# A change to a kernel

A Trainium2 kernel in raw Bass. Each change is traced through the code before it is run; then its result is given, and at the end why.

## The inputs

From the reference program:

~~~python
D_MODEL = 1024
BATCH = 1
SEQ = 1024
DEPTH = 2
GRID_W = 64
CTX_LEN = 256
CHUNK = 64
LN_EPS = 1e-5
GLA_WIDTH = D_MODEL // 2
GLA_HEADS = 4
GLA_DV = GLA_WIDTH // GLA_HEADS
GLA_DK = GLA_DV // 2
GLA_GATE_RANK = 16
GLA_GATE_NORM = 16.0
GLA_SIZES = (GLA_HEADS * GLA_DK, GLA_HEADS * GLA_DK, GLA_WIDTH, GLA_WIDTH, GLA_GATE_RANK, GLA_GATE_RANK)
GLA_COLS = sum(GLA_SIZES)
RWKV_WIDTH = D_MODEL // 2
RWKV_HEAD_DIM = 64
RWKV_HEADS = RWKV_WIDTH // RWKV_HEAD_DIM
RWKV_DECAY_RANK = 64
RWKV_ICLR_RANK = 64
RWKV_DECAY_SCALE = 0.6065306597
RWKV_GN_EPS = 64e-5
RWKV_SIZES = (RWKV_WIDTH, RWKV_WIDTH, RWKV_WIDTH, RWKV_WIDTH, RWKV_DECAY_RANK, RWKV_DECAY_RANK, RWKV_ICLR_RANK, RWKV_ICLR_RANK)
RWKV_COLS = sum(RWKV_SIZES)
EVEN_IN = GLA_COLS + RWKV_COLS
EVEN_OUT = GLA_WIDTH + RWKV_WIDTH
MLSTM_INNER = 2 * D_MODEL
MLSTM_HEADS = 4
MLSTM_DH = MLSTM_INNER // MLSTM_HEADS
QKV_BLOCK = 4
CONV_K = 3
kernel_name = 'hybrid_gla_rwkv7_mlstm_prefix_flow_block'
~~~

The reference program's inputs, by name, type and shape:

~~~text
x: float32 [1, 1024, 1024]
c: float32 [1, 1024]
ctx: float32 [1, 256, 1024]
c_ctx: float32 [1024]
mod_w: float32 [2, 1024, 3072]
mod_b: float32 [2, 3072]
ln_g: float32 [2, 1024]
ln_b: float32 [2, 1024]
e_w_in: float32 [1, 1024, 3872]
e_w_out: float32 [1, 1024, 1024]
gla_wa2_f: float32 [1, 16, 256]
gla_ba_f: float32 [1, 256]
gla_wa2_b: float32 [1, 16, 256]
gla_ba_b: float32 [1, 256]
gla_norm_g: float32 [1, 128]
rwkv_mu: float32 [1, 2304]
rwkv_w0_f: float32 [1, 512]
rwkv_ww2_f: float32 [1, 64, 512]
rwkv_w0_b: float32 [1, 512]
rwkv_ww2_b: float32 [1, 64, 512]
rwkv_a0_f: float32 [1, 512]
rwkv_wa2_f: float32 [1, 64, 512]
rwkv_a0_b: float32 [1, 512]
rwkv_wa2_b: float32 [1, 64, 512]
rwkv_k_k: float32 [1, 512]
rwkv_k_a: float32 [1, 512]
rwkv_r_k: float32 [1, 512]
rwkv_gn_g: float32 [1, 512]
rwkv_gn_b: float32 [1, 512]
o_w_in: float32 [1, 1024, 4096]
o_w_out: float32 [1, 2048, 1024]
ml_conv_w: float32 [1, 3, 3, 1, 2048]
ml_conv_b: float32 [1, 2048]
ml_wq: float32 [1, 512, 4, 4]
ml_wk: float32 [1, 512, 4, 4]
ml_wv: float32 [1, 512, 4, 4]
ml_wi_f: float32 [1, 6144, 4]
ml_bi_f: float32 [1, 4]
ml_wf_f: float32 [1, 6144, 4]
ml_bf_f: float32 [1, 4]
ml_wi_b: float32 [1, 6144, 4]
ml_bi_b: float32 [1, 4]
ml_wf_b: float32 [1, 6144, 4]
ml_bf_b: float32 [1, 4]
ml_norm_g: float32 [1, 2048]
ml_skip: float32 [1, 2048]
~~~

## The kernel

This version passes the check below. Parts that the changes do not touch are left out, as marked.

~~~python
from itertools import count as count_from
from contextlib import ExitStack, contextmanager
import numpy as np
import concourse.bass as bass
from concourse import mybir
F32 = mybir.dt.float32
F32R = mybir.dt.float32r
I32 = mybir.dt.int32
ALU = mybir.AluOpType
ACT = mybir.ActivationFunctionType
P = 128
D = 1024
CTX = 256
SEQ = 1024
T = CTX + SEQ
KT = D // P
GRID_W = 64
ROWS = SEQ // GRID_W
CH = 128
NCH = T // CH
CTXCH = CTX // CH
PIECES = [(0, 512), (512, 512), (1024, 256)]
EPS_LN = 1e-5
# ... lines 24 to 33 left out
HEADS1 = 4
DH = 512
ORDER = [list(range(NCH)), list(range(CTXCH - 1, -1, -1)) + list(range(NCH - 1, CTXCH - 1, -1))]
# ... lines 37 to 60 left out
    at, n = {}, 0
    for k, v in constants().items():
        at[k] = (n, n + v.shape[1])
# ... lines 64 to 86 left out
    def add(self, ins):
        ins.then_inc(self.sem, 1)
        self.n += 1
        return ins
    def wait(self):
        self.eng.wait_ge(self.sem, self.n)
    def publish(self, ins, sem, value):
        ins.then_inc(sem, 1)
        self.eng.wait_ge(sem, value)
    def link(self, ins):
        self.add(ins)
        self.wait()
# ... lines 99 to 103 left out
NPAIR = len(PAIR_PARAMS)
# ... lines 105 to 109 left out
TILE_PARAMS = 12
GROUPS4 = 4
GCOLS = 3 * D // GROUPS4
# ... lines 113 to 123 left out
        last = pe.transpose(G.PS[:, bank + i // 4, (i % 4) * P:(i % 4 + 1) * P], modrow[:, i * P:(i + 1) * P], G.c("ident"))
    return last
def mod_columns(dve, G, bank, layer):
    src = G.PS[:, bank:bank + 2, :].rearrange("p a b -> p (a b)")[:, 0:GCOLS].rearrange("p (i g r) -> p g i r", g=GROUPS4, r=32)
# ... lines 128 to 130 left out
    g, at, n, _ = GATE_PIECES[piece]
# ... lines 132 to 138 left out
def front_phase(nc, A, G, xnat, hi, lo, w, wlr, win):
    with ExitStack() as ctx:
        def sb(n, s):
            return ctx.enter_context(nc.sbuf_tensor(n, s, F32))
# ... lines 143 to 146 left out
    PS = G.PS
# ... lines 148 to 320 left out
    PS = G.PS
# ... lines 322 to 365 left out
def project_split(pe, PS, bank, wh, wl, hh, hl, pieces, at=0):
# ... lines 367 to 373 left out
def flat(PS, bank, rows=P, n=T):
# ... lines 375 to 381 left out
    W = GRID_W
# ... lines 383 to 387 left out
def shift_mix(dve, step, raw, out, keep, mus, done=None, value=0):
    for n in range(SHIFT_OPS):
        ins = shift_op(dve, n, raw, out, keep, mus)
# ... lines 391 to 395 left out
LRT = T // GROUPS4
# ... lines 397 to 423 left out
    PS = G.PS
# ... lines 425 to 533 left out
            step = Steps(dve, s["step"])
# ... lines 535 to 544 left out
def project_phase(nc, A, G, xnat, hi, lo, LW, LA):
    win = A.p["e_w_in"][0].rearrange("(k p) n -> p k n", p=P)
    with ExitStack() as ctx:
        def sb(n, s, t=F32):
            return ctx.enter_context(nc.sbuf_tensor(n, s, t))
# ... lines 550 to 553 left out
        wh = [sb(f"w_in0_hi{i}", [P, KT, P], F32R) for i in range(2)]
        wl = [sb(f"w_in0_lo{i}", [P, KT, P], F32R) for i in range(2)]
        outs = sb("p_out", [P, OUTS0, T])
        with nc.sbuf_tensor("w_v_hi", [P, KT, 4 * P], F32R) as wvh, nc.sbuf_tensor("w_v_lo", [P, KT, 4 * P], F32R) as wvl:
# ... lines 558 to 561 left out
        sg, aa, rt, kt, (K, R, kk, khs) = bufs[0:2], bufs[2:4], bufs[4:6], bufs[6:8], bufs[8:12]
        wab = sb("w_pair_lr", [P, 2, P])
        PL = sb("PL", [P, 2, NCH])
        half, ka1 = sb("half", [P, 2]), sb("ka1", [P, 4])
        mus, keep = sb("mix_mus", [P, 18, 4]), sb("mix_keep", [P, 18])
        blk = sb("blocks_out", [P, NCH, 2, 32])
        PS = G.PS
# ... lines 569 to 585 left out
        last = len(TILES0) - 1
# ... lines 587 to 744 left out
                def high(n):
                    if n >= 2:
                        act.wait_ge(w_in[n % 2], 16 * (n // 2))
                        act.wait_ge(s["prod"], n - 1)
                    act.activation(wh[n % 2][:], w[:, n % 2], ACT.Copy).then_inc(s["hi_ok"], 1)
# ... lines 750 to 814 left out
                step = Steps(dve, s["step"])
# ... lines 816 to 827 left out
                def link(ins):
                    prep_step.link(ins)
                def decay(p, d):
                    dve.wait_ge(s["by_act"], BY_ACT.index((f"a{d}", p, 2)) + 1)
                    if p:
                        dve.wait_ge(st[d], 64 * p)
                    for c in range(NCH):
                        t = slice(c * CH, c * CH + CH)
                        o, x = (rt[d][:, t], sg[d][:, t]) if d == 0 else (rt[d][:, t][:, ::-1], sg[d][:, t][:, ::-1])
                        prep_step.add(dve.tensor_tensor_scan(o, G.c("ones"), x, 0.0, ALU.mult, ALU.add))
                    prep_step.wait()
                    dve.tensor_tensor(sg[d], rt[d], sg[d], ALU.subtract).then_inc(s["c_ok"], 1)
# ... lines 840 to 928 left out
def rwkv_units(nc, A, G):
    with ExitStack() as ctx:
        def sb(n, s):
            return ctx.enter_context(nc.sbuf_tensor(n, s, F32))
# ... lines 933 to 936 left out
        G.cst_rwkv = sb("cst_rwkv", [P, G.ends[4] - G.ends[3]])
        U, Ut, tmp = sb("blocks", [P, 32, 32]), sb("blocks_t", [P, 32, 32]), sb("block_tmp", [P, 256])
        XQ, XE = sb("inv_first", [P, NCH, 64]), sb("inv_other", [P, NCH, 32])
# ... lines 940 to 943 left out
        S = sb("S_rwkv", [P, 2, NCH, 64])
        bonus, sG = sb("bonus_in", [P, T]), sb("sG_in", [P, T])
        PL, cols = sb("PL_all", [P, 4, 2, NCH]), sb("pair_cols_all", [P, 4, NPAIR])
        eps = sb("eps_gn", [P, 1])
        PS = G.PS
# ... lines 949 to 958 left out
        def part(c, at, d=0, n=P):
            return C[:, c, at + P * d:at + P * d + n]
        def diag(d, n, k, j):
            return N[block32(k), 0, d, slots(n), :, block32(j)]
# ... lines 963 to 1440 left out
                step = Steps(dve, s["step"])
# ... lines 1442 to 1577 left out
def gla_units(nc, A, G):
    with ExitStack() as ctx:
        def sb(n, s):
            return ctx.enter_context(nc.sbuf_tensor(n, s, F32))
# ... lines 1582 to 1587 left out
        KN, S = sb("gla_KN", [P, NCH, P]), sb("S_gla", [P, NCH, P])
# ... lines 1589 to 1591 left out
        eps = sb("eps_gla", [P, 1])
        PS = G.PS
# ... lines 1594 to 1612 left out
        def slot(d, c):
            return 8 * d + c if c < 8 else 8 + 2 * d + c
# ... lines 1615 to 1632 left out
        with phase(nc, sems) as (block, s):
# ... lines 1634 to 1911 left out
                def evict(h, i):
                    t, m = piece(i)
                    act.wait_ge(s["o_ps"], 3 * h + i + 1)
                    if h >= 2:
                        act.wait_ge(stored[h % 2], 16 * (h // 2))
                    act.activation(o[:, h % 2, t], PS[:, state_bank(h) + i, 0:m], ACT.Copy).then_inc(s["o_sb"], 1)
                    act.wait_ge(s["o_sb"], 3 * h + i + 1)
                    if h >= 2:
                        act.wait_ge(s["y_ok"], h - 1)
                    act.activation(sq[:, h % 2, t], o[:, h % 2, t], ACT.Square).then_inc(s["squared"], 1)
# ... lines 1922 to 1983 left out
            def _(dve):
                step = Steps(dve, s["step"])
# ... lines 1986 to 2007 left out
                def merge(h, lv):
                    dve.wait_ge(s["scored"], level_scored(h, lv))
                    if lv == 0:
                        dve.wait_ge(s["base_sb"], h + 1)
                        dve.wait_ge(s["bl_zero"], 4)
                    else:
                        dve.wait_ge(s["merged"], NF * h + lv)
                    dve.copy_predicated(BL[:, h % 2],
                                        G.c(f"parted{LEVELS[lv]}").bitcast(I32)[:, None, :].broadcast_to([P, 2 * NCH, BLK]),
                                        flat(PS, 0).rearrange("p (c t) -> p c t", t=BLK)).then_inc(s["merged"], 1)
# ... lines 2018 to 2038 left out
                def finish(h):
                    for i, t in enumerate([slice(0, T)] if h < GLA_HEADS - 1 else [piece(i)[0] for i in range(3)]):
                        dve.wait_ge(s["root"], h + i + 1)
                        step.link(dve.scalar_tensor_tensor(o[:, h % 2, t], o[:, h % 2, t], G.vc[:, V_GNG:V_GNG + 1], sq[:, h % 2, t], ALU.mult, ALU.mult))
                        dve.wait_ge(sg_in[h % 2], 16 * (h // 2 + 1))
                        dve.tensor_tensor(o[:, h % 2, t], o[:, h % 2, t], sG[:, h % 2, t], ALU.mult).then_inc(s["y_ok"], 1)
# ... lines 2045 to 2074 left out
def out0_phase(nc, A, G, w_out, x_of, xnew, extra):
    with ExitStack() as ctx:
        def sb(n, s, t=F32):
            return ctx.enter_context(nc.sbuf_tensor(f"{n}0", s, t))
        w, y = G.w_next, G.y_next
        wh, wl = sb("w_out_hi", [P, KT, D], F32R), sb("w_out_lo", [P, KT, D], F32R)
# ... lines 2081 to 2084 left out
        st = sb("stats", [P, 2, 2, 6])
        mv, rstd = sb("mean_var", [P, 2, 2]), sb("rstd", [P, 2, 2])
        eps = sb("eps_ln", [P, 1])
        PS = G.PS
# ... lines 2089 to 2093 left out
        with phase(nc, sems) as (block, s):
            w_in, t_in = [s["w_in0"], s["w_in1"]], [s["t_in0"], s["t_in1"]]
            y_in, x_in = [s[f"y_in{i}"] for i in range(4)], [s["x_in0"], s["x_in1"], s["x_in2"]]
# ... lines 2097 to 2102 left out
            def _(sp):
# ... lines 2104 to 2116 left out
                def finish(n):
                    sp.wait_ge(s["added"], n + 1)
                    sp.dma_start(A.x1_d[n], xnew[:, n]).then_inc(s["stored"], 16)
                    if n + 3 < NCH:
                        sp.wait_ge(s["summed"], n + 1)
                        sp.dma_start(x[:, n % 3], x_of(n + 3)).then_inc(x_in[n % 3], 16)
# ... lines 2123 to 2176 left out
                step = Steps(dve, s["step"])
# ... lines 2178 to 2188 left out
                    step.publish(dve.scalar_tensor_tensor(rn, x[:, n % 3], ALPHA, rn, ALU.mult, ALU.add), s["summed"], n + 1)
# ... lines 2190 to 2215 left out
            def _(act):
                def high(u):
                    act.wait_ge(t_in[u % 2], 16 * (u // 2 + 1))
                    slot_used(act, u)
                    act.activation(whole(yh, u), whole(y, u), ACT.Copy).then_inc(s["th_ok"], 1)
                def root(n):
# ... lines 2222 to 2255 left out
def out_phase(nc, A, G, layer, yT_d, w_out, n_k, tiles, x_of, xnew, store, extra=None):
    with ExitStack() as ctx:
        def sb(n, s, t=F32):
            return ctx.enter_context(nc.sbuf_tensor(f"{n}{layer}", s, t))
        w = sb("w_out", [P, 2, D])
        wh, wl = sb("w_out_hi", [P, n_k, D], F32R), sb("w_out_lo", [P, n_k, D], F32R)
# ... lines 2262 to 2267 left out
        st = sb("stats", [P, 2, 2, 6])
        mv, rstd = sb("mean_var", [P, 2, 2]), sb("rstd", [P, 2, 2])
        eps = sb("eps_ln", [P, 1])
        PS = G.PS
# ... lines 2272 to 2279 left out
        with phase(nc, sems) as (block, s):
            stored, w_in = [s["stored0"], s["stored1"]], [s["w_in0"], s["w_in1"]]
            y_in, x_in = [s["y_in0"], s["y_in1"], s["y_in2"]], [s["x_in0"], s["x_in1"], s["x_in2"]]
            def split(i):
                return (s["yl_ok"], i + 1) if i < n_k else (s["yl_late"], i + 1 - n_k)
            def low(eng, g, k):
# ... lines 2286 to 2293 left out
            def _(sp):
# ... lines 2295 to 2301 left out
                def finish(n):
                    sp.wait_ge(s["added"], n + 1)
                    sp.dma_start(store(tiles[n]), xnew[:, n % ring]).then_inc(stored[n % 2], 16)
                    if n + 3 < len(tiles):
                        sp.wait_ge(s["summed"], n + 1)
                        sp.dma_start(x[:, n % 3], x_of(tiles[n + 3])).then_inc(x_in[n % 3], 16)
# ... lines 2308 to 2354 left out
                step = Steps(dve, s["step"])
# ... lines 2356 to 2369 left out
                    step.publish(dve.scalar_tensor_tensor(rn, x[:, n % 3], ALPHA, rn, ALU.mult, ALU.add), s["summed"], n + 1)
# ... lines 2371 to 2393 left out
            def _(act):
                def high(g, k):
                    i = g * n_k + k
                    m = groups[g] * P
                    if g == 0:
                        act.wait_ge(w_in[k % 2], 16 * (k // 2 + 1))
                        act.activation(wh[:, k], w[:, k % 2], ACT.Copy).then_inc(s["wh_ok"], 1)
                    act.wait_ge(y_in[i % YRING], 16 * (i // YRING + 1))
                    if i >= YRING:
                        act.wait_ge(s["used"], i - YRING + 1)
                        act.wait_ge(*split(i - YRING))
                    act.activation(yh[:, i % YRING, 0:m], y[:, i % YRING, 0:m], ACT.Copy).then_inc(s["yh_ok"], 1)
                def root(n):
# ... lines 2407 to 2435 left out
def mlstm_inputs(nc, A, G, B):
    TILES = NT1
    with ExitStack() as ctx:
        def sb(n, s, t=F32):
            return ctx.enter_context(nc.sbuf_tensor(n, s, t))
# ... lines 2441 to 2447 left out
        wh = [sb(f"w_in1_hi{i}", [P, 2, KT, P], F32R) for i in range(2)]
        wl = [sb(f"w_in1_lo{i}", [P, 2, KT, P], F32R) for i in range(2)]
        cols, wqkv, wg = B.cols, B.wqkv, B.wg
# ... lines 2451 to 2455 left out
        PS = G.PS
# ... lines 2457 to 2460 left out
        def high_part(eng, i, src=None):
            return eng.activation(wh[i][:], w[:, i] if src is None else src, ACT.Copy)
        def low_part(eng, i, src=None):
# ... lines 2464 to 2474 left out
        with phase(nc, sems) as (block, s):
# ... lines 2476 to 2584 left out
            def _(act):
                def high(t):
                    act.wait_ge(w_in[t % 2], 32 * ((t + 1) // 2))
                    if t >= 2:
                        act.wait_ge(s["z_ps"], t - 1)
                        act.wait_ge(s["lo_ok"], t - 1)
                    high_part(act, t % 2).then_inc(s["hi_ok"], 1)
# ... lines 2592 to 2658 left out
            def _(dve):
                step = Steps(dve, s["step"])
# ... lines 2661 to 2685 left out
                for t in range(TILES):
# ... lines 2687 to 2691 left out
                    col = [cols[:, t, j:j + 1] for j in range(TILE_PARAMS)]
# ... lines 2693 to 2695 left out
                    for tap in range(1, 9):
# ... lines 2697 to 2699 left out
                        ins = dve.scalar_tensor_tensor(lat, padl[:, a:a + ROWS, b:b + GRID_W], col[tap], lat, ALU.mult, ALU.add)
# ... lines 2701 to 2708 left out
                    for h in range(2):
                        dve.wait_ge(s["qh_ok"], 2 * t + h + 1)
                        c = slice(512 * h, 512 * h + 512)
                        dve.scalar_tensor_tensor(q[:, 1, c], PS[:, 3 + h, :], QSCALE, q[:, 0, c].bitcast(F32), ALU.mult, ALU.subtract).then_inc(s["ql_ok"], 1)
                    dve.wait_ge(s["gate_ps"], t + 1)
                    if t:
                        dve.wait_ge(s["gate_sb"], t)
                    dve.tensor_tensor(B.gates[:], PS[:, 5, 0:LRT], B.gates[:], ALU.add).then_inc(s["gate_sb"], 1)
# ... lines 2717 to 2730 stand in the diff
    with ExitStack() as ctx:
        def sb(n, s, t=F32):
            return ctx.enter_context(nc.sbuf_tensor(n, s, t))
# ... lines 2734 to 2750 stand in the diff
        def carve(t, pattern, i):
            return t[:].rearrange(pattern)[:, i * T:(i + 1) * T]
        gx, gl, gF = (carve(H, "p a b -> p (a b)", i) for i in range(3))
# ... lines 2754 to 2766 stand in the diff
                eng.dma_start(Mrow[:].rearrange("p d t -> p (d t)"),
                              B.M_d[h:h + 1].rearrange("o d t -> o (d t)").broadcast_to([P, 2 * SEQ])).then_inc(s["row_in"], 16)
            @block.sync
            def _(sp):
                def load_k(h, g):
                    if h:
                        sp.wait_ge(s["scored"], NG * (PAIRS1 * h - 1) + g + 1)
                    t = slice(2 * g * CH, 2 * g * CH + 2 * CH)
                    for dst, src in ((KH, B.kh_d), (KL, B.kl_d)):
                        sp.dma_start(dst[:, :, t].bitcast(F32), src[h * 4:h * 4 + 4, :, t].rearrange("k p t -> p k t")).then_inc(k_in[g], 16)
                def load_q(m):
                    if m >= 2:
                        sp.wait_ge(s["scored"], NG * (m - 1))
# ... lines 2780 to 2788 left out
                def load_skip(u):
# ... lines 2790 to 2792 left out
                    sp.dma_start(sz[:], half_rows(B.sz_d, u)).then_inc(s["z_in"], 16)
# ... lines 2794 to 2800 left out
                for g in range(EARLY, NG):
                    load_k(0, g)
                for d, rows in enumerate((gM[0:4], gl[64:68])):
                    sp.wait_ge(s["rows_ok"], d + 1)
# ... lines 2805 to 2810 stand in the diff
                sp.wait_ge(s["gturned"], 1)
                load_skip(0)
                for h in range(HEADS1):
                    m = PAIRS1 * h
                    load_q(m + 2)
                    if h + 1 < HEADS1:
                        sp.wait_ge(s["v_lo"], 4 * (h + 1))
# ... lines 2818 to 2832 left out
            def _(pe):
# ... lines 2834 to 2845 left out
                def scores(m, gs, turns):
                    h = m // PAIRS1
                    pe.wait_ge(q_in[m % 2], 32 * (m // 2 + 1))
                    for g in gs:
# ... lines 2850 to 2856 left out
                        for jj in range(2):
                            j = 2 * g + jj
                            out = PS[:, 4 + x % 4, jj * PQ:jj * PQ + PQ]
                            for kt in range(4):
# ... lines 2861 to 2863 left out
                                last = pe.matmul(out, kl, QH[:, m % 2, kt], start=False, stop=(kt == 3))
                        last.then_inc(s["scored"], 1)
                def turn(h, half, scored):
                    pe.wait_ge(s["weighted"], NG * scored)
                    pe.wait_ge(s["normed"], TQ * h + 4 * half + 4)
                    for kt in range(4):
# ... lines 2870 to 2893 stand in the diff
                gate_columns()
                scores(0, range(EARLY, NG), turns)
# ... lines 2896 to 2901 stand in the diff
                    if m + 1 < PAIRS:
                        scores(m + 1, range(EARLY, NG), turns)
                    values(2 * m + 1)
                    if i == 2:
# ... lines 2906 to 2908 left out
                        turn(h - 1, 1, m + 2)
                        turns += 1
                turn(HEADS1 - 1, 1, PAIRS)
            @block.scalar
# ... lines 2913 to 2953 stand in the diff
                gstep.link(act.activation(gl, gl, ACT.Exp, scale=-1.0))
                act.activation(gl, gl, ACT.Ln, bias=G.c("ones")[:, 0:1]).then_inc(s["l_ok"], 1)
                act.activation(rs[:, 0, 1:2], G.c("ones")[:, 0:1], ACT.Exp)
# ... lines 2957 to 2979 stand in the diff
                pool.memset(gm, 0.0).then_inc(s["zero"], 1)
                low_values(pool, 0)
                for n in range(STEPS):
                    pool.wait_ge(s["w_hi"], n + 1)
                    if n >= 2:
# ... lines 2985 to 2991 stand in the diff
                gstep = Steps(dve, s["gstep"])
                def gates():
                    low, back = slice(0, 64), slice(64, 128)
                    both = slice(0, 68)
                    gstep.add(dve.tensor_scalar(gx[low].rearrange("p (g n) -> p g n", n=LRT), PS[low, 0:GROUPS4, 0:LRT], bias[low], None, ALU.add))
                    gstep.add(dve.tensor_scalar(gx[back, 0:CTX], PS[back, 0, CTX - 1::-1], bias[back], None, ALU.add))
                    for g in range(GROUPS4 - 1, 0, -1):
# ... lines 2999 to 3007 stand in the diff
                    dve.wait_ge(s["zero"], 1)
                    for d in range(2):
                        f = slice(64 * d + 32, 64 * d + 36)
                        gstep.add(dve.scalar_tensor_tensor(gm[64 * d:64 * d + 4], gx[f], 0.0, gl[f], ALU.min, ALU.subtract))
                    gstep.wait()
                    gstep.link(dve.tensor_tensor_scan(gF[both], G.c("ones")[both, 0:1].broadcast_to([68, T]), gm[both], 0.0, ALU.mult, ALU.add))
                    gstep.publish(dve.tensor_tensor(ga[both], gx[both], gF[both], ALU.subtract), s["a_ok"], 1)
                    gstep.publish(dve.tensor_tensor_scan(gM[both], ga[both], ga[both], -3e38, ALU.max, ALU.max), s["rows_ok"], 1)
                    gstep.publish(dve.tensor_copy(gl[64:68, CTX:], gM[64:68, BACK[1]]), s["rows_ok"], 2)
# ... lines 3017 to 3019 left out
                def gate_columns():
                    for j, first in ((0, 0), (1, CTXCH)):
                        dve.wait_ge(s["gturned"], j + 1)
                        src = PS[:, 2 * j:2 * j + 2, 0:NCH * HEADS1].rearrange("p d (c h) -> p d c h", h=HEADS1)
                        dve.tensor_copy(cols[:, :, first:, :, j], src[:, :, first:]).then_inc(s["cols_ok"], 1)
                def diag(n):
                    h, i = n // TQ, n % TQ
                    if n >= 2:
                        dve.wait_ge(s["d_ok"], n - 1)
                    if i == 0:
                        dve.wait_ge(s["row_in"], 16 * (h + 1))
                    for d in range(2):
                        dve.tensor_tensor(dg[:, n % 2, d], Mrow[:, d, i * P:(i + 1) * P], G.c("neg")[:, d * P:(d + 1) * P],
                                          ALU.subtract).then_inc(s["diag_ok"], 1)
                def skip(u):
                    if u == 0:
                        dve.wait_ge(s["pcol_in"], 16)
                    dve.wait_ge(s["x_in"], 16 * (u + 1))
                    for kt in range(4):
                        dve.tensor_scalar(sx[:, kt], sx[:, kt], pcol[:, 4 * (u // 2) + kt, 11:12], None, ALU.mult).then_inc(s["skip_ok"], 1)
                def weigh(m, g, a):
                    n, x = 2 * m + a, NG * m + g
                    c = n % TQ + CTXCH
                    dve.wait_ge(s["d_ok"], n + 1)
                    dve.wait_ge(s["scored"], x + 1)
# ... lines 3045 to 3053 stand in the diff
                        for g in gs:
                            last = weigh(m, g, a)
                            if a == 1:
# ... lines 3057 to 3095 stand in the diff
                    dve.wait_ge(s["skip_ok"], 8 * h + 4 * half + 4)
                    for kt in range(4):
                        dve.wait_ge(s["turned"], 8 * h + 4 * half + kt + 1)
                        dve.scalar_tensor_tensor(sx[:, kt], PS[:, 4 + kt, :], pcol[:, 4 * h + kt, 10:11], sx[:, kt],
                                                 ALU.mult, ALU.add).then_inc(s["y_half"], 1)
                def finish(h, half):
                    dve.wait_ge(s["z_in"], 16 * (2 * h + half + 1))
                    for kt in range(4):
                        dve.wait_ge(s["y_half"], 8 * h + 4 * half + kt + 1)
                        dve.tensor_tensor(sx[:, kt], sx[:, kt], sz[:, kt], ALU.mult).then_inc(s["y_ok"], 1)
                gates()
                gate_columns()
                diag(0)
                diag(1)
                weigh_groups(0, range(EARLY))
# ... lines 3111 to 3141 stand in the diff
                finish(HEADS1 - 1, 1)
def build(nc, inputs, out):
    A = Names()
    A.p = inputs
    A.x, A.ctx, A.mod_w, A.consts = inputs["x"], inputs["ctx"], inputs["mod_w"], inputs["consts"]
    def scratch(name, shape):
        return nc.dram_tensor(name, shape, F32, kind="Internal").ap()
# ... lines 3149 to 3159 left out
    at, ends = const_layout()
    with ExitStack() as ctx:
        def sb(n, s):
            return ctx.enter_context(nc.sbuf_tensor(n, s, F32))
        G = Names()
        G.count = 0
        G.PS = ctx.enter_context(nc.psum_tensor("PS", [P, 8, 512], F32))
        G.ends = ends
        G.cst = sb("cst", [P, ends[0]])
# ... lines 3169 to 3179 left out
        G.c = const
        G.vc = sb("vc", [P, P])
        G.modc = sb("modc", [P, 2, 16, 2])
        ahead = ExitStack()
        with ExitStack() as early:
            G.cst_pair = early.enter_context(nc.sbuf_tensor("cst_pair", [P, G.ends[3] - G.ends[2]], F32))
            with nc.sbuf_tensor("LW", [P, T], F32) as LW, nc.sbuf_tensor("LA", [P, T], F32) as LA:
                with nc.sbuf_tensor("cond", [P, KT, 32], F32) as G.cond, nc.sbuf_tensor("xnat", [P, NCH, D], F32) as xnat:
                    with nc.sbuf_tensor("h0_hi", [P, KT, T], F32R) as hi, nc.sbuf_tensor("h0_lo", [P, KT, T], F32R) as lo:
# ... lines 3189 to 3193 left out
            G.y_out = early.enter_context(nc.semaphore("y_out"))
            rwkv_units(nc, A, G)
            G.w_next = ahead.enter_context(nc.sbuf_tensor("w_out0", [P, 2, D], F32, side="right"))
            G.y_next = ahead.enter_context(nc.sbuf_tensor("y_in0", [P, 4, 4 * P], F32, side="right"))
            gla_units(nc, A, G)
# ... lines 3199 to 3206 stand in the diff
                if part == 0:
                    eng.dma_start(B.cols[:], A.cols1_d.rearrange("i p j -> p i j")).then_inc(sem, 16)
                    eng.dma_start(G.cst_late[:], A.consts[:, G.ends[0]:G.ends[1]]).then_inc(sem, 16)
                if part == 1:
# ... lines 3211 to 3227 left out
        with nc.sbuf_tensor("xlast", [P, 2, D], F32) as xlast:
            out_phase(nc, A, G, 1, B.y_d, A.p["o_w_out"][0], NT1, list(range(CTXCH, NCH)), lambda t: A.x1_d[t], xlast,
                      lambda t: out[0, (t - CTXCH) * P:(t - CTXCH + 1) * P, :])
def layer1_inputs(nc, A, G, B, scratch):
    B.qh_d, B.ql_d = (scratch(n, (NT1, P, SEQ)) for n in ("qh_d", "ql_d"))
    B.kh_d, B.kl_d = (scratch(n, (NT1, P, T)) for n in ("kh_d", "kl_d"))
    B.xc_d = scratch("xc_d", (NT1, P, SEQ))
# ... lines 3235 to 3241 stand in the diff
        @block.sync
        def _(sp):
            for dst, a, b in pieces:
                sp.dma_start(dst[:], A.consts[:, a:b]).then_inc(s["in_ok"], 16)
# ... lines 3246 to 3266 left out
~~~

## The check

Each version is built for the chip and then run in the instruction-level simulator with its race detector on. The run must end, and the outputs must be finite and agree with the reference within bounds. A version can fail by a data race, a semaphore race, a deadlock, NaN or inf, wrong values, a read of memory that it has not written, or a refusal by the build. The simulator fills memory that was never written with NaN and refuses most reads of bytes that still belong to an earlier tile.

## Change 1, to the kernel above

~~~diff
--- before.py
+++ after.py
@@ -2717,14 +2717,25 @@
 TQ = SEQ // P
 PAIRS1 = TQ // 2
 PQ = 2 * P
-VCOL = [0, P, 2 * P + 2, 3 * P + 2]
 SEEN = NCH + CTXCH + 1
 def mlstm_heads(nc, A, G, B):
     def uses(d, c):
         return [j for j in range(NCH) if j < CTXCH or (j <= c if d == 0 else j >= c)]
     def slot(d, c, j):
-        return j if d == 0 else c + 1 + (j if j < CTXCH else CTXCH + j - c)
+        both = [0, 1, c]
+        if j in both:
+            return both.index(j) + NCH * d
+        return j + 1 if d == 0 else j
+    def span(d, c):
+        return slice(0, c + 1) if d == 0 else slice(c + 1, SEEN)
+    def minor(c):
+        return 0 if c < NCH // 2 + 1 else 1
+    def merged_at(c):
+        return 3 if minor(c) == 0 else 0
+    def merged_slot(c, j):
+        return slot(1 - minor(c) if j in (0, 1, c) else (0 if j < c else 1), c, j) - merged_at(c)
     NG = NCH // 2
+    AX = mybir.AxisListType.X
     EARLY = 3
     STEPS, PAIRS = HEADS1 * TQ, HEADS1 * PAIRS1
     BACK = [slice(CTX - 1, None, -1), slice(T - 1, CTX - 1, -1)]
@@ -2734,17 +2745,18 @@
         QH, QL = (sb(n, [P, 2, 4, PQ], F32R) for n in ("Q_hi", "Q_lo"))
         KH, KL = (sb(n, [P, 4, T], F32R) for n in ("K_hi", "K_lo"))
         vraw = sb("v_raw", [P, 4, NCH, P])
-        VH, VL = sb("V_hi", [P, NCH, 4 * P + 2], F32R), sb("V_lo", [P, NCH, 4 * P + 2], F32R)
+        VH, VL = sb("V_hi", [P, NCH, 4 * P], F32R), sb("V_lo", [P, NCH, 4 * P], F32R)
         cols, floor = sb("head_cols", [P, 2, NCH, HEADS1, 2]), sb("floor", [P, 2, NCH, HEADS1])
         pcol = sb("head_params", [P, NT1, TILE_PARAMS])
         Mrow = sb("M_row", [P, 2, SEQ])
         sx, sz = sb("sx_in", [P, 4, SEQ // 2]), sb("sz_in", [P, 4, SEQ // 2])
-        W = sb("weights", [P, 2, SEEN, P])
-        WH = [sb(f"weights_hi{i}", [P, SEEN, P], F32R) for i in range(2)]
-        WL = [sb(f"weights_lo{i}", [P, SEEN, P], F32R) for i in range(2)]
+        W = sb("weights", [P, 3, SEEN, P])
+        WH = [sb(f"weights_hi{i}", [P, NCH, P], F32R) for i in range(2)]
+        WL = [sb(f"weights_lo{i}", [P, NCH, P], F32R) for i in range(2)]
+        sums, least = sb("weight_sums", [P, 2, 2, P]), sb("least", [P, 2, 2, P])
         dg = sb("diag_arg", [P, 2, 2, P])
         H = sb("H", [P, TQ, DH])
-        den = sb("den", [P, 2, 2])
+        den = sb("den", [P, TQ])
         st, mv, rs = sb("h_stats", [P, 2, 6]), sb("h_mv", [P, TQ, 2]), sb("h_rstd", [P, 2, TQ])
         eps, bias = sb("eps_h", [P, 1]), B.bias
         PS = G.PS
@@ -2754,13 +2766,14 @@
         ga, gM = (t[:].rearrange("p a b -> p (a b)")[:, 0:T] for t in (sx, sz))
         gm = carve(W, "p a b c -> p (a b c)", 0)
         sems = ("zero x_ok l_ok a_ok ga_ok rows_ok gturned cols_ok m_st pcol_in floor_ok gstep gact_step "
-                "row_in k_in0 k_in1 k_in2 k_in3 k_in4 q_in0 q_in1 v_in x_in z_in v_hi v_lo w_hi w_lo scored weighted even_done d_ok diag_ok av_ps av_sb mean_ok root normed "
+                "f_ok f_st least_in0 least_in1 summed den_ps merged h_ok spread row_in k_in0 k_in1 k_in2 k_in3 k_in4 q_in0 q_in1 v_in x_in z_in v_hi v_lo w_hi w_lo scored weighted even_done d_ok diag_ok av_ps av_sb mean_ok root normed "
                 "turned skip_ok y_half y_ok step stored")
         with phase(nc, sems) as (block, s):
+            least_in = [s["least_in0"], s["least_in1"]]
             k_in, q_in = [s[f"k_in{g}"] for g in range(NG)], [s["q_in0"], s["q_in1"]]
             def low_values(eng, h):
                 for kt in range(4):
-                    q = slice(VCOL[kt], VCOL[kt] + P)
+                    q = slice(kt * P, kt * P + P)
                     eng.wait_ge(s["v_hi"], 4 * h + kt + 1)
                     eng.tensor_tensor(VL[:, :, q], vraw[:, kt], VH[:, :, q].bitcast(F32), ALU.subtract).then_inc(s["v_lo"], 1)
             def rows_in(eng, h):
@@ -2805,6 +2818,9 @@
                     sp.dma_start(B.M_d[:, d], rows[:, CTX:]).then_inc(s["m_st"], 16)
                 sp.wait_ge(s["m_st"], 32)
                 rows_in(sp, 0)
+                sp.wait_ge(s["f_ok"], 2)
+                for d in range(2):
+                    sp.dma_start(B.F_d[:, d], gl[64 * d + 32:64 * d + 36, CTX:]).then_inc(s["f_st"], 16)
                 load_q(1)
                 sp.dma_start(pcol[:], A.cols1_d.rearrange("k p j -> p k j")).then_inc(s["pcol_in"], 16)
                 sp.wait_ge(s["rows_ok"], 3)
@@ -2870,24 +2886,31 @@
                         for i in range(4):
                             last = pe.transpose(PS[:, 4 + kt, i * P:(i + 1) * P], H[:, 4 * half + i, kt * P:(kt + 1) * P], G.c("ident"))
                         last.then_inc(s["turned"], 1)
+                def den_sums(n):
+                    c = n % TQ + CTXCH
+                    pe.wait_ge(s["summed"], n + 1)
+                    if n >= 2:
+                        pe.wait_ge(s["merged"], n - 1)
+                    pe.matmul(PS[:, 2 + n % 2, 0:2 * P], G.c("ones"), sums[:, n % 2].rearrange("p d t -> p (d t)"), start=True, stop=True)
+                    pe.matmul(PS[:, 2 + n % 2, 2 * P:2 * P + 1], sums[:, n % 2, 1 - minor(c)], G.c("ones")[:, 0:1],
+                              start=True, stop=True).then_inc(s["den_ps"], 1)
                 def values(n):
                     h, i = n // TQ, n % TQ
+                    c = i + CTXCH
                     pe.wait_ge(s["w_hi"], n + 1)
                     pe.wait_ge(s["w_lo"], n + 1)
                     if i == 0:
                         pe.wait_ge(s["v_hi"], 4 * (h + 1))
                         pe.wait_ge(s["v_lo"], 4 * (h + 1))
-                    if n:
-                        pe.wait_ge(s["av_sb"], n)
-                    for d in range(2):
-                        seen = uses(d, i + CTXCH)
-                        for j in seen:
-                            wh, wl = (x[n % 2][:, slot(d, i + CTXCH, j)] for x in (WH, WL))
-                            for half, q in enumerate((slice(0, 2 * P + 2), slice(2 * P + 2, 4 * P + 2))):
-                                out = PS[:, 2 * d + half, 0:q.stop - q.start]
-                                pe.matmul(out, wh, VH[:, j, q], start=(j == seen[0]), stop=False)
-                                pe.matmul(out, wh, VL[:, j, q], start=False, stop=False)
-                                last = pe.matmul(out, wl, VH[:, j, q], start=False, stop=(j == seen[-1]))
+                    if n >= 2:
+                        pe.wait_ge(s["av_sb"], n - 1)
+                        pe.wait_ge(s["h_ok"], n - 1)
+                    for j in range(NCH):
+                        wh, wl = (x[n % 2][:, merged_slot(c, j)] for x in (WH, WL))
+                        out = PS[:, n % 2, :]
+                        pe.matmul(out, wh, VH[:, j], start=(j == 0), stop=False)
+                        pe.matmul(out, wh, VL[:, j], start=False, stop=False)
+                        last = pe.matmul(out, wl, VH[:, j], start=False, stop=(j == NCH - 1))
                     last.then_inc(s["av_ps"], 1)
                 turns = 0
                 scores(0, range(EARLY), turns)
@@ -2896,6 +2919,8 @@
                 pe.wait_ge(s["cols_ok"], 2)
                 for m in range(PAIRS):
                     h, i = m // PAIRS1, m % PAIRS1
+                    den_sums(2 * m)
+                    den_sums(2 * m + 1)
                     if m + 1 < PAIRS:
                         scores(m + 1, range(EARLY), turns)
                     values(2 * m)
@@ -2913,41 +2938,50 @@
             def _(act):
                 gstep = Steps(act, s["gact_step"])
                 def root(h, half):
-                    act.wait_ge(s["mean_ok"], TQ * h + 4 * half + 4)
+                    act.wait_ge(s["spread"], 2 * h + half + 1)
                     t = slice(4 * half, 4 * half + 4)
-                    act.activation(rs[:, 0, t], mv[:, t, 1], ACT.Sqrt, bias=eps[:]).then_inc(s["root"], 1)
+                    act.activation(rs[:, 0, t], mv[:, t, 1], ACT.Sqrt).then_inc(s["root"], 1)
                 def decay(n):
                     h, i = n // TQ, n % TQ
                     c = i + CTXCH
-                    if n >= 2:
-                        act.wait_ge(s["w_lo"], n - 1)
+                    if n >= 3:
+                        act.wait_ge(s["w_lo"], n - 2)
                     if i == 0:
                         act.wait_ge(s["row_in"], 16 * (h + 1))
                     act.wait_ge(s["diag_ok"], 2 * n + 2)
                     for d in range(2):
                         for j in uses(d, c):
                             arg = dg[:, n % 2, d] if j == c else Mrow[:, d, i * P:(i + 1) * P]
-                            last = act.activation(W[:, n % 2, slot(d, c, j)], arg, ACT.Exp, bias=cols[:, d, j, h, 0:1], scale=-1.0)
+                            last = act.activation(W[:, n % 3, slot(d, c, j)], arg, ACT.Exp, bias=cols[:, d, j, h, 0:1], scale=-1.0)
                     last.then_inc(s["d_ok"], 1)
                     if i == TQ - 1 and h + 1 < HEADS1:
                         act.wait_ge(s["d_ok"], n + 1)
                         rows_in(act, h + 1)
+                def least_rows(n):
+                    h, i = n // TQ, n % TQ
+                    act.dma_start(least[:, n % 2], B.F_d[h:h + 1, :, i * P:(i + 1) * P].broadcast_to([P, 2, P])).then_inc(least_in[n % 2], 16)
                 def high(n):
-                    if n % 2 == 0:
-                        act.wait_ge(s["even_done"], n // 2 + 1)
-                    else:
-                        act.wait_ge(s["weighted"], NG * (n // 2 + 1))
+                    at = merged_at(n % TQ + CTXCH)
+                    act.wait_ge(s["merged"], n + 1)
                     if n >= 2:
                         act.wait_ge(s["av_ps"], n - 1)
                         act.wait_ge(s["w_lo"], n - 1)
-                    act.activation(WH[n % 2][:], W[:, n % 2], ACT.Copy).then_inc(s["w_hi"], 1)
+                    act.activation(WH[n % 2][:], W[:, n % 3, at:at + NCH], ACT.Copy).then_inc(s["w_hi"], 1)
+                    if n + 2 < STEPS:
+                        least_rows(n + 2)
+                def evict(n):
+                    h, i = n // TQ, n % TQ
+                    act.wait_ge(s["av_ps"], n + 1)
+                    if h and i % 4 == 0:
+                        act.wait_ge(s["turned"], 8 * (h - 1) + i + 4)
+                    act.activation(H[:, i], PS[:, n % 2, :], ACT.Copy).then_inc(s["h_ok"], 1)
                 def values(h):
                     act.wait_ge(s["v_in"], 64 * (h + 1))
                     if h:
                         act.wait_ge(s["av_ps"], TQ * h)
                         act.wait_ge(s["v_lo"], 4 * h)
                     for kt in range(4):
-                        act.activation(VH[:, :, VCOL[kt]:VCOL[kt] + P], vraw[:, kt], ACT.Copy).then_inc(s["v_hi"], 1)
+                        act.activation(VH[:, :, kt * P:kt * P + P], vraw[:, kt], ACT.Copy).then_inc(s["v_hi"], 1)
                 act.activation(rs[:, 0, 0:1], G.c("ones")[:, 0:1], ACT.Exp)
                 act.wait_ge(s["x_ok"], 1)
                 gstep.link(act.activation(gl, gx, ACT.Abs))
@@ -2957,23 +2991,33 @@
                 act.wait_ge(s["a_ok"], 1)
                 for t, u in ((slice(0, CTX), BACK[0]), (slice(CTX, T), BACK[1])):
                     act.activation(gx[64:68, t], ga[64:68, u], ACT.Copy).then_inc(s["ga_ok"], 1)
+                act.wait_ge(s["rows_ok"], 3)
+                for d in range(2):
+                    q = slice(64 * d + 32, 64 * d + 36)
+                    act.activation(gl[q, CTX:], gx[q, CTX:], ACT.Exp).then_inc(s["f_ok"], 1)
                 values(0)
                 act.wait_ge(s["cols_ok"], 1)
                 decay(0)
                 decay(1)
                 act.wait_ge(s["cols_ok"], 2)
                 act.activation(floor[:, :, CTXCH:], cols[:, :, CTXCH:, :, 1], ACT.Exp).then_inc(s["floor_ok"], 1)
+                act.wait_ge(s["f_st"], 32)
+                least_rows(0)
+                least_rows(1)
                 for n in range(STEPS):
                     h, i = n // TQ, n % TQ
-                    high(n)
+                    if n + 2 < STEPS:
+                        decay(n + 2)
                     if i == 0 and h:
                         values(h)
-                    if n + 2 < STEPS:
-                        decay(n + 2)
-                    if i == 5:
+                    high(n)
+                    if n:
+                        evict(n - 1)
+                    if i == 4:
                         root(h, 0)
-                    if i == 1 and h:
+                    if i == 0 and h:
                         root(h - 1, 1)
+                evict(STEPS - 1)
                 root(HEADS1 - 1, 1)
             @block.gpsimd
             def _(pool):
@@ -2985,7 +3029,8 @@
                         pool.wait_ge(s["av_ps"], n - 1)
                     if n:
                         pool.wait_ge(s["w_lo"], n)
-                    pool.tensor_tensor(WL[n % 2][:], W[:, n % 2], WH[n % 2][:].bitcast(F32), ALU.subtract).then_inc(s["w_lo"], 1)
+                    at = merged_at(n % TQ + CTXCH)
+                    pool.tensor_tensor(WL[n % 2][:], W[:, n % 3, at:at + NCH], WH[n % 2][:].bitcast(F32), ALU.subtract).then_inc(s["w_lo"], 1)
             @block.vector
             def _(dve):
                 step = Steps(dve, s["step"])
@@ -2999,9 +3044,6 @@
                         at = CTX + (GROUPS4 - 1 - g) * LRT
                         gstep.add(dve.tensor_scalar(gx[back, at:at + LRT], PS[back, g, LRT - 1::-1], bias[back], None, ALU.add))
                     gstep.publish(dve.tensor_scalar(gx[back, T - LRT + CTX:], PS[back, 0, LRT - 1:CTX - 1:-1], bias[back], None, ALU.add), s["x_ok"], 1)
-                    ones = G.c("ones")[:, 0:2 * NCH].rearrange("p (c n) -> p c n", n=2)
-                    gstep.add(dve.tensor_copy(VH[:, :, 2 * P:2 * P + 2], ones))
-                    gstep.add(dve.tensor_tensor(VL[:, :, 2 * P:2 * P + 2], ones, ones, ALU.subtract))
                     gstep.add(dve.memset(gF, 0.0))
                     gstep.link(dve.memset(eps[:], EPS_LN))
                     dve.wait_ge(s["l_ok"], 1)
@@ -3045,9 +3087,14 @@
                     src = PS[:, 4 + x % 4, :].rearrange("p (j a t) -> p j a t", j=2, a=2)
                     for d in range(2):
                         js = [j for j in uses(d, c) if 2 * g <= j < 2 * g + 2]
-                        if js:
-                            w = W[:, n % 2, slot(d, c, js[0]):slot(d, c, js[0]) + len(js)]
-                            last = dve.tensor_tensor(w, src[:, js[0] - 2 * g:js[-1] + 1 - 2 * g, a], w, ALU.mult)
+                        at = [slot(d, c, j) for j in js]
+                        if len(js) == 2 and at[1] != at[0] + 1:
+                            runs = [(js[:1], at[0]), (js[1:], at[1])]
+                        else:
+                            runs = [(js, at[0])] if js else []
+                        for keys, first in runs:
+                            w = W[:, n % 3, first:first + len(keys)]
+                            last = dve.tensor_tensor(w, src[:, keys[0] - 2 * g:keys[-1] + 1 - 2 * g, a], w, ALU.mult)
                     return last
                 def weigh_groups(m, gs):
                     for a in range(2):
@@ -3057,39 +3104,56 @@
                                 last.then_inc(s["weighted"], 1)
                             elif g == NG - 1:
                                 last.then_inc(s["even_done"], 1)
+                def sum_weights(n):
+                    c = n % TQ + CTXCH
+                    if n % 2 == 0:
+                        dve.wait_ge(s["even_done"], n // 2 + 1)
+                    else:
+                        dve.wait_ge(s["weighted"], NG * (n // 2 + 1))
+                    if n >= 2:
+                        dve.wait_ge(s["den_ps"], n - 1)
+                    for d in range(2):
+                        last = dve.tensor_reduce(sums[:, n % 2, d], W[:, n % 3, span(d, c)].rearrange("p s t -> p t s"), AX, ALU.add)
+                    last.then_inc(s["summed"], 1)
+                def merge(n):
+                    h, i = n // TQ, n % TQ
+                    c = i + CTXCH
+                    b = minor(c)
+                    low, w = least[:, n % 2], W[:, n % 3]
+                    dve.wait_ge(s["den_ps"], n + 1)
+                    dve.wait_ge(least_in[n % 2], 16 * (n // 2 + 1))
+                    if n == 0:
+                        dve.wait_ge(s["floor_ok"], 1)
+                    if h and i % 4 == 0:
+                        dve.wait_ge(s["spread"], 2 * h + i // 4 - 1)
+                    col, row, flow = PS[:, 2 + n % 2, 2 * P:2 * P + 1], PS[:, 2 + n % 2, 0:2 * P], low.rearrange("p d t -> p (d t)")
+                    step.add(dve.scalar_tensor_tensor(den[:, i:i + 1], col, -1.0, floor[:, 1 - b, c, h:h + 1], ALU.mult, ALU.max))
+                    step.link(dve.scalar_tensor_tensor(flow, row, -1.0, flow, ALU.mult, ALU.max))
+                    step.add(dve.tensor_tensor(den[:, i:i + 1], col, den[:, i:i + 1], ALU.max))
+                    step.link(dve.tensor_tensor(flow, row, flow, ALU.max))
+                    step.link(dve.reciprocal(low[:, b], low[:, b]))
+                    step.link(dve.tensor_tensor(low[:, b], low[:, b], low[:, 1 - b], ALU.mult))
+                    part = w[:, span(b, c)]
+                    step.link(dve.tensor_tensor(part, part, low[:, b][:, None, :].broadcast_to([P, part.shape[1], P]), ALU.mult))
+                    mine, other = w[:, NCH * (1 - b):NCH * (1 - b) + 3], w[:, NCH * b:NCH * b + 3]
+                    dve.tensor_tensor(mine, mine, other, ALU.add).then_inc(s["merged"], 1)
                 def collect(n):
                     h, i = n // TQ, n % TQ
-                    c = i + CTXCH
                     dve.wait_ge(s["av_ps"], n + 1)
-                    if n == 0:
-                        dve.wait_ge(s["floor_ok"], 1)
-                    for d in range(2):
-                        step.add(dve.scalar_tensor_tensor(den[:, d, 0:1], PS[:, 2 * d, 2 * P:2 * P + 1], -1.0, floor[:, d, c, h:h + 1],
-                                                          ALU.mult, ALU.max))
-                    step.wait()
-                    for d in range(2):
-                        step.add(dve.tensor_tensor(den[:, d, 0:1], PS[:, 2 * d, 2 * P:2 * P + 1], den[:, d, 0:1], ALU.max))
-                    step.wait()
-                    for d in range(2):
-                        step.add(dve.reciprocal(den[:, d, 1:2], den[:, d, 0:1]))
-                    step.wait()
-                    for half in range(2):
-                        step.add(dve.tensor_scalar(H[:, i, 2 * P * half:2 * P * half + 2 * P], PS[:, half, 0:2 * P], den[:, 0, 1:2], None, ALU.mult))
-                    step.wait()
-                    for half in range(2):
-                        hh = H[:, i, 2 * P * half:2 * P * half + 2 * P]
-                        ins = dve.scalar_tensor_tensor(hh, PS[:, 2 + half, 0:2 * P], den[:, 1, 1:2], hh, ALU.mult, ALU.add)
-                        if half:
-                            step.publish(ins, s["av_sb"], n + 1)
-                        else:
-                            step.add(ins)
-                    step.link(dve.bn_stats(st[:, n % 2], H[:, i]))
-                    dve.bn_aggr(mv[:, i], st[:, n % 2]).then_inc(s["mean_ok"], 1)
+                    step.publish(dve.bn_stats(st[:, n % 2], PS[:, n % 2, :]), s["av_sb"], n + 1)
+                    if i % 4 < 3:
+                        dve.bn_aggr(mv[:, i], st[:, n % 2]).then_inc(s["mean_ok"], 1)
+                    else:
+                        t = slice(i - 3, i + 1)
+                        step.publish(dve.bn_aggr(mv[:, i], st[:, n % 2]), s["mean_ok"], n + 1)
+                        step.link(dve.scalar_tensor_tensor(den[:, t], den[:, t], EPS_LN, den[:, t], ALU.mult, ALU.mult))
+                        dve.tensor_tensor(mv[:, t, 1], mv[:, t, 1], den[:, t], ALU.add).then_inc(s["spread"], 1)
                 def normalize(h, half):
                     t = slice(4 * half, 4 * half + 4)
                     dve.wait_ge(s["root"], 2 * h + half + 1)
                     step.link(dve.reciprocal(rs[:, 0, t], rs[:, 0, t]))
                     step.link(dve.scalar_tensor_tensor(rs[:, 1, t], mv[:, t, 0], -1.0, rs[:, 0, t], ALU.mult, ALU.mult))
+                    dve.wait_ge(s["h_ok"], TQ * h + 4 * half + 4)
                     for i in range(4 * half, 4 * half + 4):
                         dve.tensor_scalar(H[:, i], H[:, i], rs[:, 0, i:i + 1], rs[:, 1, i:i + 1], ALU.mult, ALU.add).then_inc(s["normed"], 1)
                 def take(h, half):
@@ -3111,31 +3175,40 @@
                 weigh_groups(0, range(EARLY, NG))
                 diag(2)
                 diag(3)
-                for n in range(STEPS):
-                    h, i, m = n // TQ, n % TQ, n // 2
-                    if i == 0 and h:
-                        low_values(dve, h)
-                    if m + 1 < PAIRS:
-                        weigh_groups(m + 1, range(EARLY) if n % 2 == 0 else range(EARLY, NG))
-                    if i == 5:
-                        normalize(h, 0)
-                    if i == 1 and h:
-                        normalize(h - 1, 1)
-                    if i == 3:
+                for m in range(PAIRS):
+                    h, i = m // PAIRS1, m % PAIRS1
+                    n0, n1 = 2 * m, 2 * m + 1
+                    sum_weights(n0)
+                    sum_weights(n1)
+                    if i == 2:
                         skip(2 * h)
                     if i == 0 and h:
                         skip(2 * h - 1)
-                    if i == 5:
+                    merge(n0)
+                    if i == 0 and h:
+                        low_values(dve, h)
+                    merge(n1)
+                    if m:
+                        collect(n0 - 1)
+                    if m + 1 < PAIRS:
+                        weigh_groups(m + 1, range(EARLY))
+                    if i == 2:
+                        normalize(h, 0)
+                    if i == 0 and h:
+                        normalize(h - 1, 1)
+                    collect(n0)
+                    if m + 1 < PAIRS:
+                        weigh_groups(m + 1, range(EARLY, NG))
+                    if i == 2:
                         take(h, 0)
-                    if i == 1 and h:
+                        finish(h, 0)
+                    if i == 0 and h:
                         take(h - 1, 1)
-                    collect(n)
-                    if n + 4 < STEPS:
-                        diag(n + 4)
-                    if i == 5:
-                        finish(h, 0)
-                    if i == 1 and h:
                         finish(h - 1, 1)
+                    for n in (n0 + 4, n1 + 4):
+                        if n < STEPS:
+                            diag(n)
+                collect(STEPS - 1)
                 normalize(HEADS1 - 1, 1)
                 skip(2 * HEADS1 - 1)
                 take(HEADS1 - 1, 1)
@@ -3199,8 +3272,9 @@
             nc.gpsimd.sem_clear(G.y_out)
         B = Names()
         G.cst_late = sb("cst_late", [P, G.ends[1] - G.ends[0]])
-        B.gates, B.bias = sb("gates1", [P, LRT]), sb("gate_bias", [P, 1])
+        B.bias = sb("gate_bias", [P, 1])
         with ExitStack() as c1:
+            B.gates = c1.enter_context(nc.sbuf_tensor("gates1", [P, LRT], F32))
             B.cols, B.wqkv, B.wg = (c1.enter_context(nc.sbuf_tensor(n, [P, NT1] + x, F32))
                                     for n, x in (("tile_cols", [TILE_PARAMS]), ("wqkv", [3, 4]), ("w_gates", [3, 4, 4])))
             def maps_in(eng, sem, part):
@@ -3235,7 +3309,7 @@
     B.v_d = scratch("v_d", (NT1, P, NCH, P))
     B.sz_d = scratch("sz_d", (NT1, P, SEQ))
     B.y_d = scratch("y1_d", (NT1, P, SEQ))
-    B.M_d = scratch("M_d", (HEADS1, 2, SEQ))
+    B.M_d, B.F_d = scratch("M_d", (HEADS1, 2, SEQ)), scratch("F_d", (HEADS1, 2, SEQ))
     mlstm_inputs(nc, A, G, B)
 def load_consts(nc, A, G, pieces):
     with phase(nc, "in_ok") as (block, s):
~~~

### Trace

1. The diff, in order.
- Helpers: new `slot`, `span`, `minor`, `merged_at`, `merged_slot`; the ones columns leave `VH`/`VL`.
- Buffers: `W` gets three slots of 13 blocks; `WH`/`WL` shrink to 10 blocks; `sums`, `least` and `den` are new or resized.
- SP: stores `F_d` from `gl`.
- PE: `den_sums` uses banks 2 and 3; `values` uses banks 0 and 1.
- ACT: writes the `gl` exponentials, loads `least`, and runs `evict`.
- Pool: reads a window of `W`.
- DVE: `sum_weights`, `merge`, a new `collect`, a reordered loop.
- Build: `gates1` moves into `c1`; `F_d` is declared.

2. Do the slots collide? NCH=10, SEEN=13.
- c=2: direction 0 uses slots 0,1,2. Direction 1 puts 0,1,2 in 10,11,12 and 3..9 in 3..9.
- c=5: direction 0 uses 0,1,2 and 3..5 (j=2..4). Direction 1 uses 6..9 and 10..12.
- c=9: direction 0 fills 0..9, direction 1 fills 10..12.
- `minor` is 0 for c<6, with window 3..12; slots 0..2 are added to 10..12. Otherwise the window is 0..9 and 10..12 are added to 0..2.
- `merged_slot(5, ·)` gives 7,8 for j=0,1, 0..2 for j=2..4, 9 for j=5 and 3..6 for j=6..9, a full set.

The index maps are sound.

3. Does `weigh` write the right runs? For c=4, g=2, d=1, keys 4,5 have slots 12,5 and are split. For c=3, g=1, d=0, slots 3,2 are split. Keys 0,1 stay adjacent. Each group has a key in some direction, so `last` is set. Closed.

4. Is the arithmetic consistent? `low[:, b]` becomes major denominator over minor denominator and scales `span(b,c)`, which includes the three blocks added later. H is then the wanted output times the major denominator. `collect` adds `EPS_LN` times den squared to the variance, so normalization removes that factor. The row product with `ones` gives denominators over t on every partition; the column product gives them per t. The floor rows come from `gx[q, CTX:]` at partitions 32..35 and 96..99. The lines filling them before `rows_ok` 3 are left out, so their meaning remains unseen.

5. Are `F_d` and `least` ordered? ACT waits `rows_ok` 3, writes `gl`, and raises `f_ok` to 2. SP waits 2 and stores both directions, 32 on `f_st`. ACT waits 32 before `least_rows(0)`, also before the first `evict` overwrites the carved H. `least_rows(n + 2)` follows `merged >= n + 1`, so the old `least[n % 2]` has been read. Targets at n=0,2,30 are 16,32,256 on `least_in0`, matching one DMA per use. Closed.

6. Is a `W` slot overwritten early? `decay(3)` writes slot 0 after `w_lo >= 1`; Pool's `w_lo` for n=0 follows `w_hi` 1, which follows `merged` 1. For n=31 the wait is 30, covering n=28. These waits protect three slots.

7. Can the loops lock?
- First pair: ACT does `decay(2)`, then `high(0)` after `merged` 1. DVE has already summed 0 and 1, and PE emits both `den_sums` first. DVE's group for a=1 needs `d_ok` 4, reached by `decay(3)` at ACT trip 1 before `high(1)`.
- n=8: `values(1)` waits `av_ps` 8; PE's n=7 needs `h_ok` 6 (ACT trip 6) and `av_sb` 6 (DVE pair 3). DVE `low_values` gets `v_hi` before `high(8)` is needed. `root(0,1)` needs `spread` 2, from `collect(7)` before `normalize(0,1)`.
- Last: `evict(31)` and `collect(31)` precede the last root.

No cycle appears in printed lines.

8. Same-engine hazards on DVE: the `den` and `low` chain uses `step.link` between dependent operations. `collect` publishes `bn_stats` before `bn_aggr`; at i=3 it waits `mean_ok` n+1 before changing `mv`. `merge` for i=0, h=1 waits `spread` 1 before reusing `den[:, 0]`; i=4 waits 2. These close.

9. Does space fit? Change in bytes per partition: V −160, W +6656, WH/WL −6144, sums and least +4096, den +16, gates −1280: +3184. The phase's tensors sum to about 208276, against about 212,800. The remaining about 4,500 must hold `cst`, `cst_late`, `vc`, `modc` and `bias`; some constant widths are left out, so no refusal can be shown. On the moved `B.gates`: the first `gates()` instruction reads PS without any wait, so the gates had left `B.gates` before this phase.

10. PSUM banks. `den_sums(n)` writes bank 2+n%2 after `merged >= n - 1`, hence after the reads of n−2. Its two starting matmuls accumulate nothing across each other. `values(n)` writes bank n%2 only after both `av_sb >= n - 1` and `h_ok >= n - 1`. PE against readers is closed.

11. Are the two readers of bank n%2 ordered against each other? ACT: `act.wait_ge(s["av_ps"], n + 1)` then `act.activation(H[:, i], PS[:, n % 2, :], ACT.Copy).then_inc(s["h_ok"], 1)`. DVE: `dve.wait_ge(s["av_ps"], n + 1)` then `dve.bn_stats(st[:, n % 2], PS[:, n % 2, :])`. Both read all 128 partitions of one bank.
- n=0: `av_ps` 1 releases both. ACT reaches it after `high(1)`, DVE after the first weighing of pair 1. `collect(0)` waits neither `h_ok` nor anything after `evict(0)`; `evict(0)` does not wait `av_sb`.
- n=3: ACT comes after `high(4)`, released by `merge(4)`; DVE comes after `merge(5)`. `spread` is awaited only in `root`, after `evict(3)`; DVE waits `h_ok` only in `normalize`, after `collect(3)`.
- n=31: both wait `av_ps` 32 at their loop ends, so they start nearly together.

The Trainium skill's PSUM page states that ACT and DVE touching one bank and quadrant together collide, reads against reads included, with wrong data for the readers. No semaphore separates these reads.

12. Weighing. Slot maps, sums, semaphore counts and buffer reuse hold. Space is close but unproven either way. The strongest fault is the unordered ACT and DVE reads of banks 0 and 1, repeated for every n and released by one increment, notably n=31. If the detector counts only pairs with a write, nothing else printed stops this version. The forecast is a PSUM bank conflict, reported as a data race.

Verdict before the run: it fails with a data race (chance of passing: 45 in 100).

### Result

The version failed with a data race.

~~~text
PsumBankConflict: PSUM bank conflict (core 0): Activation READ(PS) and the earlier DVE READ(PS) both use PSUM bank 0, partitions 0-31, and nothing orders them: the earlier instruction is DVE instruction #1656 and engine Activation is only synchronized with DVE instructions through #1643.
Prior Instruction I-25424 : DVE BNStats wait:S[av_ps_8]>=1 out=[dt.float32@h_stats_set:[[12, 128], [1, 6]]] in=[dt.float32@PS_set:[[4096, 128], [1, 512]]]  update:S[av_sb_8]++1
Current Instruction I-24464 : ACT Activation wait:S[av_ps_8]>=1 out=[dt.float32@H_set:[[4096, 128], [1, 512]]] in=[dt.float32@PS_set:[[4096, 128], [1, 512]], 0, 1, 0] func=ActivationFunctionType.Copy  update:S[h_ok_8]++1
~~~

## Trying a fix

Step 11 found it: Activation I-24464 is `evict`'s Copy and DVE I-25424 is `collect`'s `bn_stats`; both wait `av_ps` 1 and read bank 0, so this is n=0. DVE must release the ACT read through `av_sb`, for every n.

~~~diff
--- before.py
+++ after.py
@@ -2973,4 +2973,5 @@
                     h, i = n // TQ, n % TQ
                     act.wait_ge(s["av_ps"], n + 1)
+                    act.wait_ge(s["av_sb"], n + 1)
                     if h and i % 4 == 0:
                         act.wait_ge(s["turned"], 8 * (h - 1) + i + 4)
~~~

`bn_stats(n)` raises `av_sb` to n+1 before the Copy starts, and PE still waits for both readers. The new risk is a cycle: ACT reaches `evict(2m)` after `decay(2m + 3)` and `high(2m + 1)`, which supply what DVE needs up to `collect(2m)`; `evict(2m - 1)` needs only `collect(2m - 1)`, before `normalize`. None appears. Wrong values or a later fault hidden by this early stop remain possible. Chance of passing: 77 in 100.

The patched version passed the check.

The run confirms that the wait orders the two reads and that no cycle or later fault shows; the patched version was not run on a chip. This cures the fault. "DVE must release the ACT read through `av_sb`" is too strong: `collect` could instead wait `h_ok` n + 1 before its read (not run). Given up is the overlap of ACT's copy with the statistics of the same bank, and what follows the copy on ACT's queue now also waits for DVE's `bn_stats`. PE's own `av_sb` wait is now redundant but harmless.

## Why change 1 failed

The deciding rule, stated by the message and by the Trainium skill's PSUM page, is that two engines on one bank and quadrant conflict, reads against reads included. Before the change, DVE's `collect` made every read of `values`' products. That page measured errors and wrong data for overlapping ScalarE and VectorE reads, so a chip run in which they overlap would be harmed (not run).

The trace in hindsight. Step 11 decided it, and its first case, n = 0, is the pair in the message. Two details are false. Step 6 says "For n=31 the wait is 30"; `act.wait_ge(s["w_lo"], n - 2)` gives 29, which still covers n = 28, so the finding of reuse safety holds. Step 11 says "`spread` is awaited only in `root`"; `merge` on DVE awaits it too, though that does not order ACT. Step 12's doubt whether read pairs count is settled: they do. Step 12's space doubt is settled as far as the build: the program was built. Step 7's finding of no cycle was made without the added wait; the patched version ran to its end with it. Steps 4 and 9 rested partly on left-out lines: the content of `gx`, the constant widths and how the gates left `B.gates`.

To carry over. When a change lets two engines read one PSUM bank and quadrant, here by moving one of the reads from VectorE to ScalarE, check that something orders the two readers; a shared wait on the producer, and waits that protect the next write, do not order them.
